# A change to a kernel

A Trainium2 kernel in Tile for eight cores. Each change is traced through the code before it is run; then its result is given, and at the end why.

## The inputs

From the reference program:

~~~python
D_MODEL = 1024
BATCH = 1
SEQ = 512
DEPTH = 1
PLE_DIM = 256
GLA_HEADS = 4
GLA_DK = D_MODEL // 8
GLA_DV = D_MODEL // 4
GLA_GATE_RANK = 16
GLA_GATE_TAU = 16.0
GLA_CHUNK = 64
MOBA_HEADS = 8
MOBA_DH = D_MODEL // 8
MOBA_BLOCK = 256
MOBA_TOPK = 3
MOBA_QCHUNK = 32
D_FF = 4 * D_MODEL
EPS = 1e-6
IN_SPLITS = (
    GLA_HEADS * GLA_DK,
    GLA_HEADS * GLA_DK,
    GLA_HEADS * GLA_DV,
    GLA_GATE_RANK,
    GLA_HEADS * GLA_DV,
    MOBA_HEADS * MOBA_DH,
    MOBA_HEADS * MOBA_DH,
    MOBA_HEADS * MOBA_DH,
    D_MODEL,
    D_MODEL,
)
N_IN = sum(IN_SPLITS)
kernel_name = 'hybrid_gla_moba_gated_block'
_drawn_inputs = setup_float32
def setup_float32(seed: int = 0) -> dict:
    key = jax.random.key(0)
    ks = jax.random.split(key, 20)
    def nrm(k, shape, fan_in, scale=1.0):
        return jax.random.normal(k, shape, jnp.float32) * (scale * fan_in ** -0.5)
    def gain(k, shape):
        return 1.0 + 0.05 * jax.random.normal(k, shape, jnp.float32)
    return {
        'x': jax.random.normal(ks[0], (BATCH, SEQ, D_MODEL), jnp.float32),
        'p': jax.random.normal(ks[1], (DEPTH, BATCH, SEQ, PLE_DIM), jnp.float32),
        'norm_mix': gain(ks[2], (DEPTH, D_MODEL)),
        'w_in': nrm(ks[3], (DEPTH, D_MODEL, N_IN), D_MODEL),
        'gla_gate_w2': nrm(ks[4], (DEPTH, GLA_GATE_RANK, GLA_HEADS * GLA_DK), GLA_GATE_RANK),
        'gla_gate_b': 0.1 * jax.random.normal(ks[5], (DEPTH, GLA_HEADS * GLA_DK), jnp.float32),
        'gla_out_norm': gain(ks[6], (DEPTH, GLA_HEADS, GLA_DV)),
        'moba_q_norm': gain(ks[7], (DEPTH, MOBA_DH)),
        'moba_k_norm': gain(ks[8], (DEPTH, MOBA_DH)),
        'w_branch_a': nrm(ks[9], (DEPTH, GLA_HEADS * GLA_DV, D_MODEL), GLA_HEADS * GLA_DV),
        'w_branch_b': nrm(ks[10], (DEPTH, MOBA_HEADS * MOBA_DH, D_MODEL), MOBA_HEADS * MOBA_DH),
        'w_out': nrm(ks[11], (DEPTH, D_MODEL, D_MODEL), D_MODEL, 0.5),
        'norm_mlp': gain(ks[12], (DEPTH, D_MODEL)),
        'w_up': nrm(ks[13], (DEPTH, D_MODEL, D_FF), D_MODEL),
        'w_down': nrm(ks[14], (DEPTH, D_FF, D_MODEL), D_FF, 0.5),
        'norm_ple': gain(ks[15], (DEPTH, D_MODEL)),
        'w_ple_gate': nrm(ks[16], (DEPTH, D_MODEL, D_MODEL), D_MODEL),
        'w_ple': nrm(ks[17], (DEPTH, PLE_DIM, D_MODEL), PLE_DIM, 0.5),
    }
def setup_float32(seed=0):
    import zlib
    import numpy as np
    out = dict(_drawn_inputs(seed))
    spreads = {}
    factors = {'norm_mix': 3.034,
     'gla_gate_w2': 3.316,
     'gla_gate_b': 7.771,
     'gla_out_norm': 6.732,
     'moba_q_norm': 8.0,
     'moba_k_norm': 8.0,
     'norm_ple': 200.0,
     'norm_mlp': 7.497,
     'p': 5.672,
     'w_ple_gate': 8.0,
     'w_ple': 5.676}
    for name, (base, spread) in spreads.items():
        noise = np.random.default_rng([zlib.crc32(name.encode()), seed]).standard_normal(out[name].shape)
        drawn = base * np.exp(spread * noise) if base else spread * noise
        out[name] = __import__('jax').numpy.asarray(drawn.astype(out[name].dtype))
    for name, factor in factors.items():
        out[name] = (out[name] * factor).astype(out[name].dtype)
    return out
def setup_inputs():
    return {k: jnp.asarray(v).astype(jnp.bfloat16) for k, v in setup_float32(0).items()}
~~~

## The kernel

This version passes the check below. Parts that the changes do not touch are left out, as marked.

~~~python
from contextlib import ExitStack
import numpy as np
from concourse import mybir
import concourse.bass as bass
BF = mybir.dt.bfloat16
FH = mybir.dt.float16
F32 = mybir.dt.float32
AF = mybir.ActivationFunctionType
ALU = mybir.AluOpType
C8 = ("core_a", "core_b", "hbm")
EPS = 1e-6
PLE_SCALE = 2.0 ** -5
DOWN = ((0, 1), (2, 3), (4, 5), (6,), (7,))
def input_shard_spec():
    return {
# ... lines 16 to 22 stand in the diff
    }
def kernel(tc, ins, outs):
# ... lines 25 to 31 stand in the diff
    def after(later, earlier, why):
# ... lines 33 to 40 stand in the diff
            return pool.tile(shape, dt, name=name, tag=tag, bufs=nbufs.get(tag, bufs))
        def bank(shape=None, dt=F32):
            return pp.tile(shape or [128, 512], dt, name="bank", tag="bank", bufs=8)
        S.preload_act_table_set("natural_log_exp_and_others")
        ident = sb([128, 128], BF, "ident")
        G.memset(ident[:], 1.0)
        G.affine_select(out=ident[:], in_=ident[:], compare_op=ALU.is_equal, fill=0.0, base=0, pattern=[[-1, 128]], channel_multiplier=1)
        ones = sb([128, 128], BF, "ones")
        V.memset(ones[:], 1.0)
        x = ins["x"][0]
        vecm = sb([8, 128], BF, "vecm")
        xt = [sb([128, 1024], BF, f"xt{t}") for t in range(4)]
        for t in range(4):
            nc.sync.dma_start(out=xt[t][:], in_=x[t * 128:(t + 1) * 128, :])
            if t == 0:
                nc.sync.dma_start(out=vecm[:], in_=ins["norm_mix"].rearrange("o (k p) -> (o k) p", p=128))
# ... lines 57 to 79 stand in the diff
        def paced(t, src):
            d = nc.sync.dma_start(out=t, in_=src)
            if len(chain) >= 3:
                after(d, chain[-3], "pace")
            if chain:
                nosync(d, chain[-1], "order")
            chain.append(d)
# ... lines 87 to 92 stand in the diff
        po = sb([64, 256], BF, "po")
        nc.sync.dma_start(out=po[:], in_=ins["p"][0, 0])
        xo = sb([64, 1024], BF, "xo")
        nc.sync.dma_start(out=xo[:], in_=x[bass.ds(pid * 64, 64), :])
        def wfull(name, key, kt, cols, split):
            t = sb([128, kt, cols], BF, name)
            src = ins[key][0].rearrange("(k p) c -> p k c", p=128)
# ... lines 100 to 112 stand in the diff
            src = ins[nme]
            src = src[:, :] if len(src.shape) == 2 else src[0]
            G.dma_start(out=vec[r0:r0 + n, :], in_=src.rearrange("o (k p) -> (o k) p", p=128))
        def const(v, name):
            t = sb([128, 1], F32, name)
            V.memset(t[:], v)
            return t
        c_eps = const(EPS, "c_eps")
        c_one = const(1.0, "c_one")
        c_ple = const(float(np.log(0.5 / PLE_SCALE)), "c_ple")
        smask = sb([128, 4, 64], F32, "smask")
        G.memset(smask[:], 1.0)
        G.memset(smask[:, :, 0:1], 0.0)
        gmask = sb([128, 128], BF, "gmask")
        G.memset(gmask[:], 1.0)
        G.affine_select(out=gmask[:], in_=gmask[:], compare_op=ALU.is_ge, fill=0.0, base=0, pattern=[[1, 128]], channel_multiplier=-1)
# ... lines 129 to 143 stand in the diff
            def exchange(dst, src, kind):
                nd = len(dst.shape)
                fl = {3: lambda a: a[:], 4: lambda a: a[:].rearrange("p r a t -> p r (a t)")}
                d = fl[nd](dst)
                s = sem[id(dst)]
                if kind == "a2a":
                    cc.remote_dma_broadcast_einops(d, fl[len(src.shape)](src), remote_sem=s, rearrange="R p S f -> S p R f")
                else:
                    cc.remote_dma_broadcast_einops(d, src, remote_sem=s, repeat="R p f -> S p R f")
                cc.wait_inc(s, 16, acquire=[dst[:]])
            def send_half(i, u):
                us = slice(u * 64, u * 64 + 64)
                s = s_f[i * 2 + u]
                cc.remote_dma_broadcast_einops(rf[i][us], fo[i][us], remote_sem=s, repeat="R p f -> S p R f")
                cc.wait_inc(s, 16, acquire=[rf[i][us]])
            eng = {mybir.EngineType.PE, mybir.EngineType.Activation, mybir.EngineType.DVE}
            ctx.enter_context(tc.manual_schedule(engines=eng))
            pwarm = bank([128, 128])
            def warm(n):
                for i in range(n):
                    T.matmul(pwarm[:], ones[:], ones[:], start=True, stop=True)
            warm(21)
            identh = sb([128, 128], FH, "identh")
            V.tensor_copy(identh[:], ident[:])
            ss = [sb([128, 1], F32, f"ss{t}") for t in range(4)]
            hT = [sb([128, 4, 512], FH, f"hT{i}") for i in range(2)]
            gmix = sb([128, 8], F32, "gmix")
            junk = [sb([128, 1024], BF, "junk", 2) for t in range(4)]
            def ss_act(t):
                S.activation(junk[t][:], xt[t][:], AF.Square, accum_out=ss[t][:])
            def ss_vec(t, e):
                e.scalar_tensor_tensor(out=junk[t][:], in0=xt[t][:], scalar=1.0, in1=xt[t][:], op0=ALU.mult, op1=ALU.mult, accum_out=ss[t][:])
            pvm = bank([128, 8], BF)
            T.transpose(pvm[:], vecm[:], ident[0:8, 0:8])
            V.tensor_copy(gmix[:], pvm[:])
            ss_act(0)
            for t in range(4):
                pt = [bank([128, 4, 128], BF) for i in range(2)]
                for k in range(8):
                    T.transpose(pt[k // 4][:, k % 4, :], xt[t][:, k * 128:(k + 1) * 128], ident[:])
                tsl = slice(t * 128, (t + 1) * 128)
                for i in range(2):
                    if i == 0 or t == 0:
                        V.tensor_tensor(out=hT[i][:, :, tsl], in0=pt[i][:], in1=gmix[:, i * 4:i * 4 + 4].unsqueeze(2).to_broadcast([128, 4, 128]), op=ALU.mult)
                    else:
                        for k in range(4):
                            S.activation(hT[i][:, k, tsl], pt[i][:, k, :], AF.Identity, scale=gmix[:, 4 + k:5 + k])
# ... lines 191 to 195 left out
            r1 = sb([128, 4], F32, "r1")
            r2 = sb([128, 4], F32, "r2")
            ms = sb([128, 4], F32, "ms")
            for t in range(4):
                V.tensor_scalar(out=ms[:, t:t + 1], in0=ss[t][:], scalar1=1.0 / 1024, scalar2=EPS, op0=ALU.mult, op1=ALU.add)
            S.activation(lnms[:], ms[:], AF.Ln)
            S.activation(r1[:], lnms[:], AF.Exp, scale=-0.5)
            S.activation(r2[:], lnms[:], AF.Exp, scale=-1.0)
            De = sb([128, 4, 128], BF, "De")
            Dr = sb([128, 4, 128], FH, "Dr")
            for t in range(4):
                G.tensor_scalar(out=De[:, t, :], in0=ident[:], scalar1=ms[:, t:t + 1], scalar2=128 * EPS, op0=ALU.mult, op1=ALU.mult)
            for t in range(4):
# ... lines 209 to 214 stand in the diff
                    T.matmul(tile[:], w[:, k, :], hk(k), start=(k == 0), stop=(k == 7))
                    if fill and k in fill:
                        fill[k]()
                return tile
            def sumsq(sq):
                p = bank()
                T.matmul(p[:], ones[:], sq[:], start=True, stop=False, skip_group_check=True)
# ... lines 222 to 266 stand in the diff
                S.activation(rk[:], p[:], AF.Ln, scale=1.0 / 128)
                S.activation(rk[:], rk[:], AF.Exp, scale=-0.5)
            for k in range(4, 8):
# ... lines 270 to 321 stand in the diff
                T.matmul(psc[:, 0:w], qn[:, i * 128:(i + 1) * 128], kn[:, 0:w], start=True, stop=True)
                V.tensor_tensor_reduce(out=sc[i][:, 0:w], in0=psc[:, 0:w], in1=bias[:, 384 - i * 128:512], scale=1.0, scalar=3e38, op0=ALU.add, op1=ALU.min, accum_out=nmx[i][:])
                S.activation(P[i][:, 0:w], sc[i][:, 0:w], AF.Exp, bias=nmx[i][:], scale=-1.0, accum_out=rsum[i][:])
            def inv(i):
# ... lines 326 to 363 stand in the diff
                    T.matmul(prb[:, t * 128:(t + 1) * 128], ones[:], Dr[:, t, :], start=True, stop=True)
                S.copy(rB[:], prb[:])
            def f_PT(i):
                ppt = bank()
                for j in range(i + 1):
# ... lines 369 to 437 stand in the diff
            S.activation(tgb[:], gb[:], AF.Tanh, scale=0.5)
            S.preload_act_table_set("natural_log_exp_and_others")
            pvl = bank([128, 16], BF)
            T.transpose(pvl[:], vecl[:], ident[0:16, 0:16])
            vl = sb([128, 16], F32, "vl")
            V.tensor_copy(vl[:], pvl[:])
            V.tensor_scalar(out=vl[:, 0:8], in0=vl[:, 0:8], scalar1=0.5, scalar2=None, op0=ALU.mult)
            V.tensor_scalar(out=vl[:, 8:16], in0=vl[:, 8:16], scalar1=PLE_SCALE, scalar2=None, op0=ALU.mult)
            ident2 = sb([128, 128], BF, "ident2")
            V.tensor_scalar(out=ident2[:], in0=ident[:], scalar1=2.0, scalar2=None, op0=ALU.mult)
            identf = sb([128, 128], F32, "identf")
            V.tensor_copy(identf[:], ident[:])
            pyb = bank()
# ... lines 451 to 472 stand in the diff
            x1 = sb([128, 8, 64], F32, "x1")
            x1g = [sb([128, 2, 64], FH, f"x1g{i}") for i in range(4)]
            sq1 = sb([128, 8, 64], BF, "sq1")
            for q, kh in ((0, 0), (1, 0), (0, 1), (1, 1), (2, 0), (2, 1), (3, 0), (3, 1)):
# ... lines 477 to 483 stand in the diff
                    exchange(rh[q], x1g[q][:].rearrange("p k t -> p (k t)"), "ag")
                    S.activation(sq1[:, hs, :], px1[q][:], AF.Square, scale=0.5)
                    S.mul(x1[:, hs, :], px1[q][:], 0.5)
            pn = bank([128, 64])
            for k in range(8):
                T.matmul(pn[:], ones[:], sq1[:, k, :], start=(k == 0), stop=(k == 7))
            rm = sb([128, 64], F32, "rm")
            V.tensor_scalar(out=rm[:], in0=pn[:], scalar1=1.0 / 1024, scalar2=EPS, op0=ALU.mult, op1=ALU.add)
            x1s = sb([128, 2, 64], F32, "x1s")
            V.tensor_tensor(out=x1s[:], in0=x1[:, 6:8, :], in1=rm[:].unsqueeze(1).to_broadcast([128, 2, 64]), op=ALU.mult)
            rmi = V.reciprocal(rm[:], rm[:])
            x1l = sb([128, 6, 64], F32, "x1l")
            G.tensor_tensor(out=x1l[:], in0=x1[:, 0:6, :], in1=vl[:, 8:14].unsqueeze(2).to_broadcast([128, 6, 64]), op=ALU.mult)
            rmg = sb([128, 8, 64], F32, "rmg")
            V.tensor_tensor(out=rmg[:], in0=rm[:].unsqueeze(1).to_broadcast([128, 8, 64]), in1=vl[:, 8:16].unsqueeze(2).to_broadcast([128, 8, 64]), op=ALU.mult)
            wd, wd_dmas = wfull("wd", "w_down", 4, 1024, 2)
            after(wd_dmas[0], rmi, "exchange first")
            wpl, _ = wfull("wpl", "w_ple", 2, 1024, 1)
            wpg, _ = wfull("wpg", "w_ple_gate", 8, 1024, 4)
            poT = sb([128, 2, 64], BF, "poT")
            ppo = bank([128, 128], BF)
            for k in range(2):
                T.transpose(ppo[:, k * 64:(k + 1) * 64], po[:, k * 128:(k + 1) * 128], ident[0:64, 0:64])
            V.tensor_copy(poT[:], ppo[:].rearrange("p (k t) -> p k t", k=2))
            pw = sb([128, 512], F32, "pw")
            pds = {}
            def embed():
                ppw = bank()
                for k in range(2):
                    for u in range(2):
                        T.matmul(ppw[u * 64:(u + 1) * 64, :], poT[:, k, :], wpl[:, k, u * 512:(u + 1) * 512], start=(k == 0), stop=(k == 1))
                S.mul(pw[:], ppw[:], 0.5)
                for c in (3, 4):
                    pds[c] = bank([128, 1, 64])
                    T.matmul(pds[c][:, 0, :], identf[:], x1s[:, c - 3, :], start=True, stop=False, skip_group_check=True)
            aT = sb([128, 4, 512], BF, "aT")
            pu = [bank() for f in range(4)]
            for q in range(4):
                for f in range(4):
                    for k in range(2):
                        T.matmul(pu[f][:], wu[:, q * 2 + k, f * 128:(f + 1) * 128], rh[q][:, :, k, :], start=(q == 0 and k == 0), stop=(q == 3 and k == 1))
                    if q == 3:
                        rl = sb([128, 512], FH, "rl", 2)
                        S.activation(rl[:], pu[f][:], AF.Relu)
                        V.tensor_mul(aT[:, f, :], rl[:], rl[:])
            x2b = sb([128, 8, 64], FH, "x2b")
            x2g = sb([128, 8, 64], FH, "x2g")
            sq2 = sb([128, 8, 64], BF, "sq2")
            sd = [sb([128, 8, len(ms_), 64], BF, f"sd{i}") for i, ms_ in enumerate(DOWN)]
            def down(c):
                n = len(DOWN[c])
                if c == 4:
                    for h in range(2):
                        pt = bank([128, 256])
# ... lines 538 to 540 left out
                else:
                    pt = [bank() for i in range(n)]
# ... lines 543 to 552 left out
            def reduce(c):
# ... lines 554 to 563 left out
                else:
                    t1 = sb([128, 2, 64], F32, "t1")
                    t2 = sb([128, 2, 64], F32, "t2")
# ... lines 567 to 618 left out
            base = sb([128, 512], F32, "base")
# ... lines 620 to 622 left out
            for i in range(2):
                hh = slice(i * 256, (i + 1) * 256)
                tg = sb([128, 256], F32, "tg", 2)
# ... lines 626 to 634 left out
~~~

## The check

Each version is built for the chip and then run in the instruction-level simulator with its race detector on. The run must end, and the outputs must be finite and agree with the reference within bounds. A version can fail by a data race, a semaphore race, a deadlock, NaN or inf, wrong values, a read of memory that it has not written, or a refusal by the build. The simulator fills memory that was never written with NaN and refuses most reads of bytes that still belong to an earlier tile. Tile gives a tile its slot at its first write; tiles of one tag take their slots in the order in which the code first writes them, while other ready work may be reordered; a deadlock over slots is found when the kernel is built.

## Change 1, to the kernel above

~~~diff
--- before.py
+++ after.py
@@ -16,7 +16,8 @@
         "p": (None, None, C8, None),
         "gla_gate_w2": (None, None, ("core_a", "core_b")),
         "gla_gate_b": (None, ("core_a", "core_b")),
-        "gla_out_norm": (None, ("core_a", "core_b"), "hbm"),
+        "gla_out_norm": (None, ("core_a", "core_b"), None),
+        "w_branch_a": (None, None, C8),
         "w_branch_b": (None, None, C8),
         "w_up": (None, None, C8),
         "w_down": (None, C8, None),
@@ -25,7 +26,7 @@
     nc = tc.nc
     V, S, G, T = nc.vector, nc.scalar, nc.gpsimd, nc.tensor
     out = outs[0]
-    pid = nc.sync.partition_id()
+    pid = nc.partition_id()
     def nosync(later, earlier, why):
         tc.add_manual_dep(later.ins if hasattr(later, "ins") else later, (earlier.ins if hasattr(earlier, "ins") else earlier).name,
                           mybir.DependencyInfo(mybir.DependencyClass.NoSync, mybir.DependencyReason.DATA), reason=why)
@@ -33,8 +34,8 @@
         tc.add_manual_dep(later.ins if hasattr(later, "ins") else later, (earlier.ins if hasattr(earlier, "ins") else earlier).name,
                           mybir.DependencyInfo(mybir.DependencyClass.Sync, mybir.DependencyReason.DATA), reason=why)
     with tc.sbuf_pool(name="sb", bufs=1) as pool, tc.psum_pool(name="ps", bufs=1) as pp:
-        shared = dict(x1="wgk", pw="wmk", base="wmq", sc="junk", th="rqk", rl="sq", tg="P", y1="silu", y="tgb", xoT="wgr",
-                      x1l="wga", t1="enb0", t2="enb1", x1s="eb0", x1g0="kdT0", x1g1="kdT1", x1g2="qdT0", x1g3="qdT1", rmg="wgb", x2b="az0", x2g="az1", sq1="mz0", sq2="mz1", oan="cz0", r4="cz1", sg0="sq", sg1="sq", aT="hT0", sd0="xt0", sd1="xt1", sd2="xt2", sd3="xt3")
+        shared = dict(x1="wgk", pw="wmk", base="wmq", sc="junk", rl="sq", tg="P", xoT="wgr",
+                      x1l="wga", rmg="wgb", aT="hT0", sd0="xt0", sd1="xt1", sd2="xt2", sd3="xt3", x2b="kn", x2g="qn", sq1="sqo", oe="rqk", ol="rqk")
         nbufs = dict(PT=4, junk=2, rqk=2, gx=2, sq=2, P=4)
         def sb(shape, dt, name, bufs=1):
             tag = shared.get(name, name)
@@ -57,23 +58,22 @@
         w_in = ins["w_in"][0].rearrange("(k p) c -> p k c", p=128)
         hq = pid // 2
         wlr = sb([128, 8, 16], BF, "wlr")
-        wv = sb([128, 8, 256], BF, "wv")
-        def wblk(name, off, by):
-            t = sb([128, 8, 128], BF, name)
-            nc.sync.dma_start(out=t[:], in_=w_in[:, :, bass.ds(by * 128 + off, 128)])
+        def wblk(name, off, by, n=128):
+            t = sb([128, 8, n], BF, name)
+            nc.sync.dma_start(out=t[:], in_=w_in[:, :, bass.ds(by * n + off, n)])
             return t
-        slopes = np.repeat((2.0 ** (-np.arange(1, 9, dtype=np.float64)))[:, None], 128, axis=1).astype(np.float32)
-        slope_t = nc.inline_tensor(slopes, name="slopes_c")
-        slope = sb([128, 1], F32, "slope")
+        per_core = np.stack([2.0 ** (-np.arange(1, 9, dtype=np.float64)), np.arange(8) % 2], axis=1)
+        slope_t = nc.inline_tensor(np.repeat(per_core[:, None, :], 128, axis=1).astype(np.float32), name="slopes_c")
+        slope = sb([128, 2], F32, "slope")
         nc.sync.dma_start(out=wlr[:], in_=w_in[:, :, 2048:2064])
         wmk = wblk("wmk", 4112, pid)
         wmq = wblk("wmq", 3088, pid)
-        nc.sync.dma_start(out=slope[:], in_=slope_t[bass.ds(pid, 1), :].rearrange("o p -> p o"))
+        nc.sync.dma_start(out=slope[:], in_=slope_t[bass.ds(pid, 1), :, :].rearrange("o p c -> p (o c)"))
         wgk = wblk("wgk", 512, hq)
         wgq = wblk("wgq", 0, hq)
-        nc.sync.dma_start(out=wv[:, :, 0:128], in_=w_in[:, :, bass.ds(pid * 128 + 1024, 128)])
-        wgr = wblk("wgr", 2064, pid)
-        nc.sync.dma_start(out=wv[:, :, 128:256], in_=w_in[:, :, bass.ds(pid * 128 + 5136, 128)])
+        wgv = wblk("wgv", 1024, hq, 256)
+        wgr = wblk("wgr", 2064, hq, 256)
+        wmv = wblk("wmv", 5136, pid)
         wga = wblk("wga", 6160, pid)
         wgb = wblk("wgb", 7184, pid)
         chain = []
@@ -87,6 +87,8 @@
             return d
         wb = sb([128, 8, 128], BF, "wb")
         paced(wb[:], ins["w_branch_b"][0].rearrange("(k p) c -> p k c", p=128))
+        wa = sb([128, 8, 128], BF, "wa")
+        paced(wa[:], ins["w_branch_a"][0].rearrange("(k p) c -> p k c", p=128))
         vecl = sb([16, 128], BF, "vecl")
         for i, nme in enumerate(("norm_mlp", "norm_ple")):
             nc.sync.dma_start(out=vecl[i * 8:i * 8 + 8, :], in_=ins[nme].rearrange("o (k p) -> (o k) p", p=128))
@@ -100,13 +102,13 @@
             n = kt // split
             ds = [paced(t[:, i * n:(i + 1) * n, :], src[:, i * n:(i + 1) * n, :]) for i in range(split)]
             return t, ds
-        wa, _ = wfull("wa", "w_branch_a", 8, 1024, 4)
         wo = sb([128, 8, 1024], BF, "wo")
         wo_src = ins["w_out"][0].rearrange("(k p) c -> p k c", p=128)
-        paced(wo[:, 0:4, :], wo_src[:, 0:4, :])
+        paced(wo[:, 0:2, :], wo_src[:, 0:2, :])
+        paced(wo[:, 2:4, :], wo_src[:, 2:4, :])
         paced(wo[:, 4:6, :], wo_src[:, 4:6, :])
-        vec = sb([4, 128], BF, "vec")
-        rows = [("gla_gate_b", 0, 1), ("moba_q_norm", 1, 1), ("moba_k_norm", 2, 1), ("gla_out_norm", 3, 1)]
+        vec = sb([5, 128], BF, "vec")
+        rows = [("gla_gate_b", 0, 1), ("moba_q_norm", 1, 1), ("moba_k_norm", 2, 1), ("gla_out_norm", 3, 2)]
         w2 = sb([16, 128], BF, "w2")
         G.dma_start(out=w2[:], in_=ins["gla_gate_w2"][0])
         for nme, r0, n in rows:
@@ -129,15 +131,16 @@
         G.affine_select(out=gmask[:, 64:128], in_=gmask[:, 64:128], compare_op=ALU.is_ge, fill=0.0, base=-64, pattern=[[0, 64]], channel_multiplier=1)
         bias = sb([128, 512], F32, "bias")
         G.iota(bias[:], pattern=[[1, 512]], base=-384, channel_multiplier=-1, allow_small_or_imprecise_dtypes=True)
-        G.tensor_scalar(out=bias[:], in0=bias[:], scalar1=slope[:], scalar2=-1.0, op0=ALU.mult, op1=ALU.mult)
+        G.tensor_scalar(out=bias[:], in0=bias[:], scalar1=slope[:, 0:1], scalar2=-1.0, op0=ALU.mult, op1=ALU.mult)
         G.affine_select(out=bias[:], in_=bias[:], compare_op=ALU.is_ge, fill=1e30, base=384, pattern=[[-1, 512]], channel_multiplier=1)
-        ra = sb([128, 8, 2, 64], BF, "ra")
+        rs = sb([128, 8, 256], BF, "rs")
+        ra = [sb([128, 8, 256], FH, f"ra{i}") for i in range(2)]
         rb = [sb([128, 8, 256], FH, f"rb{i}") for i in range(2)]
-        rg = [sb([128, 8, 64], FH, f"rg{i}") for i in range(2)]
+        ry = sb([128, 8, 64], FH, "ry")
         rh = [sb([128, 8, 2, 64], FH, f"rh{i}") for i in range(4)]
         rd = [sb([128, 8, len(ms_), 64], BF, f"rd{i}") for i, ms_ in enumerate(DOWN)]
         rf = [sb([128, 8, 256], BF, f"rf{i}") for i in range(2)]
-        recv = [ra] + rb + rg + rh + rd + rf
+        recv = [rs] + ra + rb + [ry] + rh + rd + rf
         with tc.collective(replica_groups=[list(range(8))], shared_outs=[t[:] for t in recv], sems=len(recv) + 2) as cc, ExitStack() as ctx:
             sem = {id(t): s for t, s in zip(recv[:-2], cc.sems)}
             s_f = cc.sems[len(recv) - 2:]
@@ -209,6 +212,11 @@
                 G.tensor_scalar(out=Dr[:, t, :], in0=identh[:], scalar1=r1[:, t:t + 1], scalar2=1.0, op0=ALU.mult, op1=ALU.mult)
             def hk(k):
                 return hT[k // 4][:, k % 4, :]
+            zt = pid % 2
+            def ho(k, t=None):
+                return hT[k // 4][:, k % 4, bass.ds(zt * 256, 256) if t is None else bass.ds(zt * 256 + t * 128, 128)]
+            def own(a, n):
+                return a[:, bass.ds(zt * n, n)]
             def proj(w, tile=None, fill=None):
                 tile = tile if tile is not None else bank()
                 for k in range(8):
@@ -222,45 +230,43 @@
                 for t in range(4):
                     T.matmul(p[:, t * 128:(t + 1) * 128], ones[:], De[:, t, :], start=False, stop=True, skip_group_check=True)
                 return p
-            gl = sb([128, 4, 16], FH, "gl")
-            glrT = sb([16, 512], FH, "glrT")
-            vc = sb([128, 4], F32, "vc")
+            gl = sb([128, 2, 16], FH, "gl")
+            glrT = sb([16, 256], FH, "glrT")
+            vc = sb([128, 5], F32, "vc")
             rk = sb([128, 512], F32, "rqk", 2)
             rq = sb([128, 512], F32, "rqk", 2)
             kn = sb([128, 512], FH, "kn")
             qn = sb([128, 512], FH, "qn")
-            az = [sb([128, 256], F32, f"az{h}") for h in range(2)]
-            mz = [sb([128, 256], F32, f"mz{h}") for h in range(2)]
-            cz = [sb([128, 256], F32, f"cz{h}") for h in range(2)]
+            az = sb([128, 256], F32, "az")
+            mz = sb([128, 256], F32, "mz")
+            cz = sb([128, 256], F32, "cz")
             nqg = sb([128, 1], F32, "nqg")
             ngb = sb([128, 1], F32, "ngb")
             sqk = sb([128, 512], BF, "sq", 2)
             sqq = sb([128, 512], BF, "sq", 2)
-            hs = [slice(0, 256), slice(256, 512)]
             pmk = bank()
             for k in range(4):
                 T.matmul(pmk[:], wmk[:, k, :], hk(k), start=(k == 0), stop=False)
-            plr = bank([128, 4, 16])
-            for t in range(4):
+            plr = bank([128, 2, 16])
+            for t in range(2):
                 for k in range(8):
-                    T.matmul(plr[:, t, :], hk(k)[:, t * 128:(t + 1) * 128], wlr[:, k, :], start=(t == 0 and k == 0), stop=(k == 7), skip_group_check=True)
-            V.tensor_tensor(out=gl[:], in0=plr[:], in1=r1[:].unsqueeze(2).to_broadcast([128, 4, 16]), op=ALU.mult)
+                    T.matmul(plr[:, t, :], ho(k, t), wlr[:, k, :], start=(t == 0 and k == 0), stop=(k == 7), skip_group_check=True)
+            V.tensor_tensor(out=gl[:], in0=plr[:], in1=own(r1, 2).unsqueeze(2).to_broadcast([128, 2, 16]), op=ALU.mult)
             def f_glrT():
-                pglr = bank([16, 512], FH)
-                for t in range(4):
+                pglr = bank([16, 256], FH)
+                for t in range(2):
                     T.transpose(pglr[:, t * 128:(t + 1) * 128], gl[:, t, :], identh[:])
                 V.tensor_copy(glrT[:], pglr[:])
-                pv = bank([128, 4], BF)
-                T.transpose(pv[:], vec[:], ident[0:4, 0:4])
+                pv = bank([128, 5], BF)
+                T.transpose(pv[:], vec[:], ident[0:5, 0:5])
                 V.tensor_copy(vc[:], pv[:])
                 V.tensor_scalar(out=nqg[:], in0=vc[:, 1:2], scalar1=-1.0, scalar2=None, op0=ALU.mult)
                 V.tensor_scalar(out=ngb[:], in0=vc[:, 0:1], scalar1=-1.0, scalar2=None, op0=ALU.mult)
             def f_z():
-                pz = bank()
+                pz = bank([128, 256])
                 T.matmul(pz[:], w2[:], glrT[:], start=True, stop=True)
-                for h in range(2):
-                    V.tensor_scalar(out=mz[h][:], in0=pz[:, hs[h]], scalar1=vc[:, 0:1], scalar2=0.0, op0=ALU.add, op1=ALU.min)
-                    V.scalar_tensor_tensor(out=az[h][:], in0=mz[h][:], scalar=2.0, in1=pz[:, hs[h]], op0=ALU.mult, op1=ALU.subtract)
+                V.tensor_scalar(out=mz[:], in0=pz[:], scalar1=vc[:, 0:1], scalar2=0.0, op0=ALU.add, op1=ALU.min)
+                V.scalar_tensor_tensor(out=az[:], in0=mz[:], scalar=2.0, in1=pz[:], op0=ALU.mult, op1=ALU.subtract)
                 V.scalar_tensor_tensor(out=kn[:], in0=pmk[:], scalar=vc[:, 2:3], in1=rk[:], op0=ALU.mult, op1=ALU.mult)
             def f_ssk():
                 p = sumsq(sqk)
@@ -270,52 +276,59 @@
                 T.matmul(pmk[:], wmk[:, k, :], hk(k), start=False, stop=(k == 7))
             S.activation(sqk[:], pmk[:], AF.Square)
             pmq = proj(wmq, fill={1: f_glrT, 2: f_ssk, 4: f_z})
-            for h in range(2):
-                S.activation(az[h][:], az[h][:], AF.Exp, bias=ngb[:])
-                S.activation(az[h][:], az[h][:], AF.Ln, bias=c_one[:])
-                V.tensor_sub(mz[h][:], mz[h][:], az[h][:])
-                V.tensor_tensor_scan(out=cz[h][:], data0=smask[:].rearrange("p a b -> p (a b)"), data1=mz[h][:], initial=0.0, op0=ALU.mult, op1=ALU.add)
-                if h == 0:
-                    S.activation(sqq[:], pmq[:], AF.Square)
-            eb = [sb([128, 256], F32, f"eb{h}") for h in range(2)]
-            enb = [sb([128, 256], F32, f"enb{h}") for h in range(2)]
-            dec = sb([128, 8], F32, "dec")
-            kdT = [sb([128, 256], BF, f"kdT{h}") for h in range(2)]
-            qdT = [sb([128, 256], BF, f"qdT{h}") for h in range(2)]
-            qd2 = sb([128, 8, 64], BF, "qd2")
-            def decays(h):
-                S.activation(enb[h][:], cz[h][:], AF.Exp, scale=-1.0 / 16)
-                S.activation(eb[h][:], cz[h][:], AF.Exp, scale=1.0 / 16)
-                S.activation(dec[:, 4 * h:4 * h + 4], cz[h][:].rearrange("p (n c) -> p n c", c=64)[:, :, 63], AF.Exp, scale=1.0 / 16)
-            def f_ssq():
-                p = sumsq(sqq)
-                decays(0)
-                S.activation(rq[:], p[:], AF.Ln)
-                S.activation(rq[:], rq[:], AF.Exp, scale=-0.5)
-                decays(1)
-            pk = proj(wgk, fill={4: f_ssq})
-            V.tensor_mul(kdT[0][:], pk[:, hs[0]], enb[0][:])
+            S.activation(az[:], az[:], AF.Exp, bias=ngb[:])
+            S.activation(az[:], az[:], AF.Ln, bias=c_one[:])
+            V.tensor_sub(mz[:], mz[:], az[:])
+            V.tensor_tensor_scan(out=cz[:], data0=smask[:].rearrange("p a b -> p (a b)"), data1=mz[:], initial=0.0, op0=ALU.mult, op1=ALU.add)
+            S.activation(sqq[:], pmq[:], AF.Square)
+            eb = sb([128, 256], F32, "eb")
+            enb = sb([128, 256], F32, "enb")
+            dec = sb([128, 4], F32, "dec")
+            dcum = sb([128, 4], F32, "dcum")
+            V.memset(dcum[:, 0:1], 1.0)
+            kdT = sb([128, 256], BF, "kdT")
+            qdT = sb([128, 256], BF, "qdT")
+            qd2 = sb([128, 4, 64], BF, "qd2")
+            qc = sb([128, 4, 64], BF, "qc")
+            def proj_own(w):
+                tile = bank([128, 256])
+                for k in range(8):
+                    T.matmul(tile[:], w[:, k, :], ho(k), start=(k == 0), stop=(k == 7))
+                return tile
+            pk = proj_own(wgk)
+            pssq = sumsq(sqq)
+            S.activation(enb[:], cz[:], AF.Exp, scale=-1.0 / 16)
+            S.activation(eb[:], cz[:], AF.Exp, scale=1.0 / 16)
+            S.activation(dec[:], cz[:].rearrange("p (n c) -> p n c", c=64)[:, :, 63], AF.Exp, scale=1.0 / 16)
+            S.activation(rq[:], pssq[:], AF.Ln)
+            S.activation(rq[:], rq[:], AF.Exp, scale=-0.5)
+            V.tensor_mul(kdT[:], pk[:], enb[:])
+            pq = proj_own(wgq)
+            V.scalar_tensor_tensor(out=qdT[:], in0=pq[:], scalar=128.0 ** -0.5, in1=eb[:], op0=ALU.mult, op1=ALU.mult)
             V.scalar_tensor_tensor(out=qn[:], in0=pmq[:], scalar=nqg[:], in1=rq[:], op0=ALU.mult, op1=ALU.mult)
-            V.tensor_mul(kdT[1][:], pk[:, hs[1]], enb[1][:])
-            pq = proj(wgq)
-            for h in range(2):
-                V.scalar_tensor_tensor(out=qdT[h][:], in0=pq[:, hs[h]], scalar=128.0 ** -0.5, in1=eb[h][:], op0=ALU.mult, op1=ALU.mult)
-            G.tensor_tensor(out=qd2[:, 1:4, :], in0=qdT[0][:, 64:256].rearrange("p (n c) -> p n c", c=64), in1=dec[:, 0:3].unsqueeze(2).to_broadcast([128, 3, 64]), op=ALU.mult)
-            G.tensor_tensor(out=qd2[:, 4:8, :], in0=qdT[1][:].rearrange("p (n c) -> p n c", c=64), in1=dec[:, 3:7].unsqueeze(2).to_broadcast([128, 4, 64]), op=ALU.mult)
-            vt = [sb([128, 4, 128], FH, f"vt{i}") for i in range(2)]
-            def vproj(pt, half, t):
+            V.tensor_tensor_scan(out=dcum[:, 1:4], data0=dec[:, 0:3], data1=smask[:, 0:3, 0], initial=1.0, op0=ALU.mult, op1=ALU.add)
+            qdc = qdT[:].rearrange("p (n c) -> p n c", c=64)
+            G.tensor_tensor(out=qd2[:, 1:4, :], in0=qdc[:, 1:4, :], in1=dec[:, 0:3].unsqueeze(2).to_broadcast([128, 3, 64]), op=ALU.mult)
+            G.tensor_tensor(out=qc[:], in0=qdc, in1=dcum[:].unsqueeze(2).to_broadcast([128, 4, 64]), op=ALU.mult)
+            vt0 = sb([128, 2, 256], FH, "vt0")
+            vt1 = sb([128, 4, 128], FH, "vt1")
+            def gproj(pt, t):
                 for k in range(8):
-                    T.matmul(pt[:, t, :], hk(k)[:, t * 128:(t + 1) * 128], wv[:, k, half * 128:(half + 1) * 128], start=(t == 0 and k == 0), stop=(k == 7), skip_group_check=True)
+                    T.matmul(pt[:, t, :], ho(k, t), wgv[:, k, :], start=(t == 0 and k == 0), stop=(k == 7), skip_group_check=True)
+            def mproj(pt, t):
+                for k in range(8):
+                    T.matmul(pt[:, t, :], hk(k)[:, t * 128:(t + 1) * 128], wmv[:, k, :], start=(t == 0 and k == 0), stop=(k == 7), skip_group_check=True)
             P = [sb([128, 512], BF, "P", 4) for i in range(4)]
             rsum = [sb([128, 1], F32, "rsum", 4) for i in range(4)]
             dgp = [sb([128, 128], BF, "dgp", 4) for i in range(4)]
             nmx = [sb([128, 1], F32, "nmx", 4) for i in range(4)]
             sc = [sb([128, 512], F32, "sc", 2) for i in range(4)]
             PT = [sb([128, 512], BF, "PT", 4) for i in range(4)]
-            R = [sb([128, 128], BF, f"R{n}") for n in range(7)]
-            AT = sb([128, 4, 128], BF, "AT")
+            R = [sb([128, 256], BF, f"R{n}") for n in range(4)]
+            AT = sb([128, 2, 128], BF, "AT")
+            sS = sb([128, 256], BF, "sS")
             rB = sb([128, 512], F32, "rB")
-            kd = sb([128, 4, 128], BF, "kd")
+            kd = sb([128, 2, 128], BF, "kd")
             def scores(i):
                 w = (i + 1) * 128
                 psc = bank()
@@ -326,38 +339,38 @@
                 V.reciprocal(rsum[i][:], rsum[i][:])
                 G.tensor_scalar(out=dgp[i][:], in0=ident[:], scalar1=rsum[i][:], scalar2=1.0, op0=ALU.mult, op1=ALU.mult)
             def f_kdT():
-                pkt = bank([128, 512], BF)
-                for t in range(4):
-                    T.transpose(pkt[:, t * 128:(t + 1) * 128], kdT[t // 2][:, (t % 2) * 128:(t % 2 + 1) * 128], ident[:])
-                S.copy(kd[:], pkt[:].rearrange("p (t c) -> p t c", t=4))
+                pkt = bank([128, 256], BF)
+                for t in range(2):
+                    T.transpose(pkt[:, t * 128:(t + 1) * 128], kdT[:, t * 128:(t + 1) * 128], ident[:])
+                S.copy(kd[:], pkt[:].rearrange("p (t c) -> p t c", t=2))
             def f_A():
-                pA = bank()
-                for t in range(4):
-                    o = slice((t % 2) * 128, (t % 2 + 1) * 128)
-                    T.matmul(pA[:, t * 128:(t + 1) * 128], kdT[t // 2][:, o], qdT[t // 2][:, o], start=True, stop=True)
-                V.tensor_tensor(out=AT[:], in0=pA[:].rearrange("p (t c) -> p t c", t=4), in1=gmask[:].unsqueeze(1).to_broadcast([128, 4, 128]), op=ALU.mult)
-            pgv = bank([128, 4, 128])
-            vproj(pgv, 0, 0)
-            vproj(pgv, 0, 1)
+                pA = bank([128, 256])
+                for t in range(2):
+                    o = slice(t * 128, (t + 1) * 128)
+                    T.matmul(pA[:, o], kdT[:, o], qdT[:, o], start=True, stop=True)
+                V.tensor_tensor(out=AT[:], in0=pA[:].rearrange("p (t c) -> p t c", t=2), in1=gmask[:].unsqueeze(1).to_broadcast([128, 2, 128]), op=ALU.mult)
+            pgv = bank([128, 2, 256])
+            gproj(pgv, 0)
             f_kdT()
             scores(0)
             scores(1)
+            gproj(pgv, 1)
+            V.tensor_tensor(out=vt0[:], in0=pgv[:], in1=own(r2, 2).unsqueeze(2).to_broadcast([128, 2, 256]), op=ALU.mult)
             scores(2)
-            vproj(pgv, 0, 2)
             scores(3)
-            vproj(pgv, 0, 3)
-            V.tensor_tensor(out=vt[0][:], in0=pgv[:], in1=r2[:].unsqueeze(2).to_broadcast([128, 4, 128]), op=ALU.mult)
             def f_kv():
                 pkv = [bank(), bank()]
-                for n in range(7):
+                for n in range(4):
                     t, o = n // 2, (n % 2) * 64
-                    T.matmul(pkv[n % 2][:, t * 128:(t + 1) * 128], kd[o:o + 64, t, :], vt[0][o:o + 64, t, :], start=True, stop=True)
-                V.tensor_copy(R[0][:], pkv[0][:, 0:128])
-                for n in range(1, 7):
+                    T.matmul(pkv[n % 2][:, t * 256:(t + 1) * 256], kd[o:o + 64, t, :], vt0[o:o + 64, t, :], start=True, stop=True)
+                V.tensor_copy(R[0][:], pkv[0][:, 0:256])
+                for n in range(1, 4):
                     t = n // 2
-                    if n < 5:
-                        inv(n - 1)
-                    V.scalar_tensor_tensor(out=R[n][:], in0=R[n - 1][:], scalar=dec[:, n - 1:n], in1=pkv[n % 2][:, t * 128:(t + 1) * 128], op0=ALU.mult, op1=ALU.add)
+                    V.scalar_tensor_tensor(out=R[n][:], in0=R[n - 1][:], scalar=dec[:, n - 1:n], in1=pkv[n % 2][:, t * 256:(t + 1) * 256], op0=ALU.mult, op1=ALU.add)
+                V.tensor_scalar(out=sS[:], in0=R[3][:], scalar1=dec[:, 3:4], scalar2=None, op0=ALU.mult)
+                exchange(rs, sS[:], "ag")
+                for n in range(4):
+                    inv(n)
             def f_rB():
                 prb = bank()
                 for t in range(4):
@@ -369,69 +382,81 @@
                     T.matmul(ppt[:, j * 128:(j + 1) * 128], P[i][:, j * 128:(j + 1) * 128], dgp[i][:], start=True, stop=True)
                 w = (i + 1) * 128
                 S.copy(PT[i][:, 0:w], ppt[:, 0:w])
-            S.preload_act_table_set("exp_and_others")
-            pgr = proj(wgr, fill={0: f_A, 3: f_kv, 5: f_rB})
-            gx = sb([128, 512], F32, "gx", 2)
-            V.tensor_mul(gx[:], pgr[:], rB[:])
+            pgr = bank([128, 2, 256])
+            fill = {(0, 0): f_A, (0, 4): f_kv, (1, 0): f_rB}
+            for i in range(2):
+                for k in range(8):
+                    T.matmul(pgr[:, i, :], wgr[:, k, i * 128:(i + 1) * 128], ho(k), start=(i == 0 and k == 0), stop=(k == 7), skip_group_check=True)
+                    if (i, k) in fill:
+                        fill[i, k]()
+            gx = sb([128, 2, 256], F32, "gx", 2)
+            V.tensor_tensor(out=gx[:], in0=pgr[:], in1=own(rB, 256).unsqueeze(1).to_broadcast([128, 2, 256]), op=ALU.mult)
             pmv = bank([128, 4, 128])
-            vproj(pmv, 1, 0)
+            mproj(pmv, 0)
+            mproj(pmv, 1)
             f_PT(0)
             f_PT(1)
-            vproj(pmv, 1, 1)
+            mproj(pmv, 2)
             f_PT(2)
-            th = sb([128, 512], F32, "th")
-            S.activation(th[:], gx[:], AF.Tanh, scale=0.5)
-            silu = sb([128, 512], FH, "silu")
-            V.scalar_tensor_tensor(out=silu[:], in0=th[:], scalar=1.0, in1=gx[:], op0=ALU.add, op1=ALU.mult)
-            vproj(pmv, 1, 2)
-            po_a = bank()
-            for t in range(4):
-                T.matmul(po_a[:, t * 128:(t + 1) * 128], vt[0][:, t, :], AT[:, t, :], start=(t == 0), stop=False, skip_group_check=True)
-            for n in range(1, 8):
-                T.matmul(po_a[:, n * 64:(n + 1) * 64], R[n - 1][:], qd2[:, n, :], start=False, stop=(n == 7), skip_group_check=True)
-            sa = sb([128, 8, 2, 64], BF, "sa")
-            sqo = sb([128, 512], BF, "sqo")
-            S.activation(sqo[:], po_a[:], AF.Square)
+            mproj(pmv, 3)
             f_PT(3)
-            vproj(pmv, 1, 3)
-            V.tensor_tensor(out=vt[1][:], in0=pmv[:], in1=r1[:].unsqueeze(2).to_broadcast([128, 4, 128]), op=ALU.mult)
-            pso = sumsq(sqo)
-            S.copy(sa[:, :, 1, :], pso[:].rearrange("p (r t) -> p r t", t=64))
-            hog = sb([128, 1], F32, "hog")
-            V.tensor_scalar(out=hog[:], in0=vc[:, 3:4], scalar1=0.5, scalar2=None, op0=ALU.mult)
-            V.scalar_tensor_tensor(out=sa[:, :, 0, :], in0=po_a[:].rearrange("p (r t) -> p r t", t=64), scalar=hog[:],
-                                   in1=silu[:].rearrange("p (r t) -> p r t", t=64), op0=ALU.mult, op1=ALU.mult)
-            exchange(ra, sa, "a2a")
+            V.tensor_tensor(out=vt1[:], in0=pmv[:], in1=r1[:].unsqueeze(2).to_broadcast([128, 4, 128]), op=ALU.mult)
+            oe = sb([128, 2, 256], F32, "oe")
+            silu = sb([128, 2, 256], F32, "silu")
+            S.activation(oe[:], gx[:], AF.Exp, scale=-1.0)
+            S.activation(oe[:], oe[:], AF.Ln, bias=c_one[:])
+            pga = bank()
+            for k in range(4):
+                T.matmul(pga[:], wga[:, k, :], hk(k), start=(k == 0), stop=False)
             sbb = [sb([128, 256], FH, f"sbb{i}") for i in range(2)]
             for h in range(2):
                 po_b = bank([128, 256])
                 for i in (2 * h, 2 * h + 1):
                     o = slice((i % 2) * 128, (i % 2 + 1) * 128)
                     for j in range(i + 1):
-                        T.matmul(po_b[:, o], vt[1][:, j, :], PT[i][:, j * 128:(j + 1) * 128], start=(j == 0), stop=(j == i))
-                lastb = V.tensor_copy(sbb[h][:], po_b[:])
+                        T.matmul(po_b[:, o], vt1[:, j, :], PT[i][:, j * 128:(j + 1) * 128], start=(j == 0), stop=(j == i))
+                V.tensor_copy(sbb[h][:], po_b[:])
                 exchange(rb[h], sbb[h][:], "ag")
+            Sin = sb([128, 256], BF, "Sin")
+            V.tensor_scalar(out=Sin[:], in0=rs[:, bass.ds(hq * 2, 1), :].rearrange("p o c -> p (o c)"), scalar1=slope[:, 1:2], scalar2=None, op0=ALU.mult)
+            po_a = bank([128, 2, 256])
+            for i in range(2):
+                o = slice(i * 128, (i + 1) * 128)
+                for t in range(2):
+                    T.matmul(po_a[:, i, t * 128:(t + 1) * 128], vt0[:, t, o], AT[:, t, :], start=(i == 0 and t == 0), stop=False, skip_group_check=True)
+                for n in range(1, 4):
+                    T.matmul(po_a[:, i, n * 64:(n + 1) * 64], R[n - 1][:, o], qd2[:, n, :], start=False, stop=False, skip_group_check=True)
+            for i in range(2):
+                T.matmul(po_a[:, i, :], Sin[:, i * 128:(i + 1) * 128], qc[:].rearrange("p n c -> p (n c)"), start=False, stop=True, skip_group_check=True)
+            sqo = sb([128, 2, 256], BF, "sqo")
+            S.activation(sqo[:], po_a[:], AF.Square)
+            for k in range(4, 8):
+                T.matmul(pga[:], wga[:, k, :], hk(k), start=False, stop=(k == 7))
+            pso = bank([128, 256])
+            for i in range(2):
+                T.matmul(pso[:], ones[:], sqo[:, i, :], start=(i == 0), stop=False, skip_group_check=True)
+            for i in range(2):
+                T.matmul(pso[:], ones[:], own(De, 2), start=False, stop=(i == 1), skip_group_check=True)
+            r4 = sb([128, 256], F32, "r4")
+            S.activation(r4[:], pso[:], AF.Ln, scale=1.0 / 256)
+            S.activation(r4[:], r4[:], AF.Exp, scale=-0.5)
+            S.activation(oe[:], oe[:], AF.Exp, scale=-1.0)
+            S.preload_act_table_set("exp_and_others")
+            V.tensor_mul(silu[:], oe[:], gx[:])
+            V.tensor_tensor(out=silu[:], in0=silu[:], in1=r4[:].unsqueeze(1).to_broadcast([128, 2, 256]), op=ALU.mult)
+            sa = [sb([128, 256], FH, f"sa{i}") for i in range(2)]
+            for i in range(2):
+                lasta = V.scalar_tensor_tensor(out=sa[i][:], in0=po_a[:, i, :], scalar=vc[:, 3 + i:4 + i], in1=silu[:, i, :], op0=ALU.mult, op1=ALU.mult)
+                exchange(ra[i], sa[i][:], "ag")
             d = paced(wo[:, 6:8, :], wo_src[:, 6:8, :])
-            after(d, lastb, "exchange first")
+            after(d, lasta, "exchange first")
             wu = sb([128, 8, 512], BF, "wu")
             wu_src = ins["w_up"][0].rearrange("(k p) c -> p k c", p=128)
-            paced(wu[:, 0:4, :], wu_src[:, 0:4, :])
-            sg = [sb([128, 8, 64], FH, f"sg{i}") for i in range(2)]
-            pga = proj(wga)
             ga = sb([128, 512], F32, "gx", 2)
             V.tensor_mul(ga[:], pga[:], rB[:])
-            S.preload_act_table_set("natural_log_exp_and_others")
-            rap = ra[:].rearrange("p (h z) a t -> p h z a t", z=2)
-            r4 = sb([128, 4, 64], F32, "r4")
-            V.tensor_tensor(out=r4[:], in0=rap[:, :, 0, 1, :], in1=rap[:, :, 1, 1, :], op=ALU.add)
-            S.activation(r4[:], r4[:], AF.Ln, scale=1.0 / 256)
-            S.activation(r4[:], r4[:], AF.Exp, scale=-0.5)
-            S.preload_act_table_set("exp_and_others")
-            S.activation(sg[0][:], ga[:].rearrange("p (r t) -> p r t", t=64), AF.Tanh, scale=0.5)
-            exchange(rg[0], sg[0], "a2a")
             pgb = proj(wgb)
-            oan = sb([128, 4, 2, 64], FH, "oan")
-            V.tensor_tensor(out=oan[:], in0=rap[:, :, :, 0, :], in1=r4[:].unsqueeze(2).to_broadcast([128, 4, 2, 64]), op=ALU.mult)
+            tga = sb([128, 512], FH, "tga")
+            S.activation(tga[:], ga[:], AF.Tanh, scale=0.5)
             gb = sb([128, 512], F32, "gx", 2)
             V.tensor_mul(gb[:], pgb[:], rB[:])
             tgb = sb([128, 512], FH, "tgb")
@@ -451,22 +476,24 @@
             for i in range(2):
                 for r in range(8):
                     T.matmul(pyb[:, i * 256:(i + 1) * 256], wb[:, r, :], rb[i][:, r, :], start=(i == 0 and r == 0), stop=(r == 7), skip_group_check=True)
-            lastg = V.scalar_tensor_tensor(out=sg[1][:], in0=tgb[:].rearrange("p (r t) -> p r t", t=64), scalar=1.0,
-                                   in1=pyb[:].rearrange("p (r t) -> p r t", t=64), op0=ALU.add, op1=ALU.mult)
-            exchange(rg[1], sg[1], "a2a")
-            d = paced(wu[:, 4:8, :], wu_src[:, 4:8, :])
-            after(d, lastg, "exchange first")
-            y1 = sb([128, 8, 64], FH, "y1")
-            y = sb([128, 8, 64], FH, "y")
-            for hf in range(2):
-                pya = bank([128, 4, 64])
-                for j in range(4):
-                    jj = hf * 4 + j
-                    for r in range(8):
-                        T.matmul(pya[:, j, :], wa[:, r, jj * 128:(jj + 1) * 128], oan[:, r // 2, r % 2, :], start=(r == 0), stop=(r == 7))
-                hs = slice(hf * 4, hf * 4 + 4)
-                V.scalar_tensor_tensor(out=y1[:, hs, :], in0=rg[0][:, hs, :], scalar=1.0, in1=pya[:], op0=ALU.add, op1=ALU.mult)
-                V.tensor_add(y[:, hs, :], y1[:, hs, :], rg[1][:, hs, :])
+            yb = sb([128, 512], F32, "yb")
+            V.scalar_tensor_tensor(out=yb[:], in0=tgb[:], scalar=1.0, in1=pyb[:], op0=ALU.add, op1=ALU.mult)
+            ya = sb([128, 512], F32, "ya")
+            sy = sb([128, 8, 64], FH, "sy")
+            pya = [bank([128, 256]) for z in range(2)]
+            for i in range(2):
+                for z in range(2):
+                    for h in range(4):
+                        T.matmul(pya[z][:], wa[:, h * 2 + i, :], ra[i][:, 2 * h + z, :], start=(i == 0 and h == 0), stop=(i == 1 and h == 3))
+            for z in range(2):
+                zs = slice(z * 256, z * 256 + 256)
+                V.scalar_tensor_tensor(out=ya[:, zs], in0=tga[:, zs], scalar=1.0, in1=pya[z][:], op0=ALU.add, op1=ALU.mult)
+                lastg = V.tensor_add(sy[:, 4 * z:4 * z + 4, :].rearrange("p r t -> p (r t)"), ya[:, zs], yb[:, zs])
+            exchange(ry, sy, "a2a")
+            for q in range(4):
+                d = paced(wu[:, 2 * q:2 * q + 2, :], wu_src[:, 2 * q:2 * q + 2, :])
+                if q == 0:
+                    after(d, lastg, "exchange first")
             px1 = [bank([128, 2, 64]) for i in range(4)]
             for m in range(8):
                 T.matmul(px1[m // 2][:, m % 2, :], xo[:, m * 128:(m + 1) * 128], ident2[0:64, 0:64], start=(m % 2 == 0), stop=False, skip_group_check=True)
@@ -477,7 +504,7 @@
                 for k in range(kh * 4, kh * 4 + 4):
                     for m in range(2):
                         mc = (q * 2 + m) * 128
-                        T.matmul(px1[q][:, m, :], wo[:, k, mc:mc + 128], y[:, k, :], start=False, stop=(k == 7), skip_group_check=True)
+                        T.matmul(px1[q][:, m, :], wo[:, k, mc:mc + 128], ry[:, k, :], start=False, stop=(k == 7), skip_group_check=True)
                 if kh == 1:
                     hs = slice(q * 2, q * 2 + 2)
                     V.tensor_tensor(out=x1g[q][:], in0=px1[q][:], in1=vl[:, hs].unsqueeze(2).to_broadcast([128, 2, 64]), op=ALU.mult)
~~~

### Trace

1. Hunks in order.
- Shard spec: `gla_out_norm` loses its "hbm" split; `w_branch_a` becomes `(None, None, C8)`.
- `pid = nc.partition_id()` replaces the sync-only call.
- `shared`: many aliases dropped; new `x2b="kn"`, `x2g="qn"`, `sq1="sqo"`, `oe="rqk"`.
- Weights: `wgv` [128,8,256], `wgr` 256 wide, `wmv`; `slope` gains a second column; `wa` [128,8,128]; `vec` 5 rows.
- Receive buffers: `rs`, two `ra`, one `ry`.
- GLA now runs on 256 own tokens per core, with helpers `ho` and `own`.
- State exchange `sS` -> `rs`, then `Sin`, `po_a`, `r4`, `silu` by Exp/Ln, `sa[i]` -> `ra[i]`.
- Branch output is a column shard `sy`, sent by a2a to `ry`; `wo` reads `ry`.

2. Core mapping. `hq = pid // 2`, `zt = pid % 2`. Core 5 has head 2, tokens 256..511. `gla_gate_b` is split over core_a and core_b, 512/128 = 4 pieces, one per head, and `gla_out_norm` now uses the same split, giving [1,1,256]. `src[0]` is [1,256], rearranged to [2,128], which fills `vec[3:5]`. Column offsets: v at 1024 + hq*256, r at 2064 + hq*256, MoBA v at 512+512+1024+16+1024+1024+1024 = 5136. All match `IN_SPLITS`.

3. `vec` transposed gives `pv` [128,5] in bf16, an odd count. The Trainium skill's PSUM page says the last slot is paired with zero and the next half-word is zeroed. That half-word is outside the five columns and the bank is the tile's own, so `vc` is right. `vc[:, 3 + i:4 + i]` stays within 5.

4. `slope_t` is [8,128,2]; slice [1,128,2] becomes [128,2] with column 0 the slope and column 1 the parity. `bias` uses `slope[:, 0:1]`, `Sin` uses `slope[:, 1:2]`. The merge `(o c)` has o of size 1, so it names two adjacent values.

5. Are dynamic operands legal on PE, DVE and ACT? `pid` is now taken on `nc`, not only on sync; `ho` steps inside the free dimension, starts at 0 or 256 elements, plus 128 for t = 1, and keeps dim 0 as partitions. `own(De, 2)` is [128,2,128] against a `pso` of 256 columns, equal counts. `own(r1, 2)` covers columns 0..1 or 2..3 of 4. In bounds.

6. Gate. `gl` -> `pglr` [16,256] -> `pz` [128,256]. `mz = min(z,0)`; `az = 2mz - pz`, then Exp with `ngb` gives exp(-|z|); the difference is log-sigmoid. `smask` flattens to 256, equal to `mz`. `dec` has 4 chunk ends. `dcum[:, 0:1]` is memset to 1; the scan has data1 `smask[:, 0:3, 0]`, zeros from `G.memset(smask[:, :, 0:1], 0.0)`, so `dcum` = 1, d0, d0d1, d0d1d2. All four columns are written before `qc` reads them.

7. `qd2[:, 0]` is never written. Readers use `for n in range(1, 4)`, so it is never read. `qc` writes all four chunks.

8. State. `R[0]` = kv0; `R[n] = dec[n-1] R[n-1] + kv_n`. First trip n=1 reads `pkv[1][:, 0:256]`; last, n=3, reads `pkv[1][:, 256:512]`. Does the second `start=True` in a bank lose the first? It clears bits, not data, and the first group is finished. Row halves 0-63 and 64-127 go to separate banks, so two row tiles never share one. `sS = dec3 * R3` is the true state after 256 tokens.

9. `exchange(rs, sS[:], "ag")`: rs [128,8,256], so `fl[3]`. Each core reads slot `hq * 2`, the even core of its head. For core 5 that is slot 4. Even cores multiply by 0, and the slot holds finite data after `wait_inc(s, 16, acquire=[dst[:]])`. Odd cores add `Sin` times `qc`, the query decayed from token 256. The send precedes every use of the remote state and depends on local work only, so no cycle between cores.

10. Semaphores. `recv` counts 1+2+2+1+4+5+2 = 17; `sems` = 19; `recv[:-2]` takes 15 and `s_f` begins at index 15, four semaphores for `i * 2 + u`. No sharing.

11. `po_a` fills one bank (2x256 fp32 = 2 KiB). Only (i=0,t=0) starts. Others find clear bits on first touch and overwrite; n=1..3 and `Sin` add. `pgv` and `pgr` use the same pattern. `pga` is split k 0..3 then 4..7 in its own bank, so starts elsewhere do not clear it.

12. Norm. `De` sums to 128*EPS*ms per token; adding it twice gives 256*EPS*ms, and Ln scales by 1/256. The missing q factor r1 is thereby normalised; `vt0` takes r2 for k and v. `silu = exp(-ln(1+exp(-gx))) * gx` needs no 0.5, and the old `hog` factor is gone. gx has a spread near 3, so exp(-gx) stays far from overflow. `rsum` and `rB` keep their writers.

13. Tables: Exp, Ln and Square run before `S.preload_act_table_set("exp_and_others")`, which now stands after the last Exp of `oe`; `tga` and `tgb` Tanh follow. `f_rB` and `f_PT` copies are fillers in every set. Closed.

14. Branch output. `ra[i][:, 2 * h + z, :]` is head h, half z, channel half i; `wa[:, h * 2 + i, :]` is rows h*256+i*128. `pya[z]` starts at (i=0,h=0), stops at (1,3), one bank each. `ya[:, zs]` with `tga[:, zs]` matches tokens. `sy[:, 4z:4z+4]` covers all eight 64-token blocks; a2a gives `ry[:, R, :]`, columns R*128.., matching `wo[:, k]`. The factor 2 is kept by `ident2`.

15. Tags. `rqk` has 2 slots: rk, rq, then oe. oe takes rk's slot, whose last reader `kn` is earlier. `x2b`/`x2g` take kn and qn after the scores. `sq1` [128,8,64] bf16 equals `sqo` at 1024 B, last read by `pso`. `aT` on hT0: last reader `pgb`. `x1l` on wga: `pga` is finished. Three `gx` users over 2 slots: gb waits for gx, last read by the silu multiply, earlier on DVE.

16. Banks. Around `pgr`: pgr, pA, two pkv, prb make five, beside the banks of the last two `scores` until DVE has read them. Around `pso`: pga, po_b, po_a, pso. pya (2), pyb and px1 (4) make seven; pyb and pya are read by DVE without needing px1, so they free regardless. No slot cycle.

17. Space. Shrinking: `wa` -14336 and halved GLA tiles about -9 KiB. Growing: receive buffers +9216, weights +4096, ya/yb +4096, and unaliased tiles. Net about +3 KiB; the total cannot be formed with lines left out.

18. Pacing. `wo[:, 6:8]` waits on `lasta` and the first `wu` on `lastg`; both are DVE work independent of those loads. The earlier `wo` quarters cover 0:2, 2:4, 4:6. `pu` uses `wu` slices 0..7, all loaded. PSUM operands: each DVE instruction has one PSUM tensor; GpSimd sees only SBUF (`qdT`, `dcum`, `dec`).

19. No fault is found. The riskiest new access is `rs[:, bass.ds(hq * 2, 1), :]`, closed by `cc.wait_inc(s, 16, acquire=[dst[:]])` and the zero factor on even cores. What remains is builder treatment of dynamic operands and SBUF space. The forecast is a pass.

Verdict before the run: it passes the check (chance of passing: 80 in 100).

### Result

The version was refused by the build.

~~~text
ValueError: Not enough space for pool "sb" with 209.96875 kb per partition, max_allocated=0 in MemoryType.SB. There was 207.8740234375 kb per partition left
Pool allocated at kernel.py:45
~~~

## Trying a fix

The message asks 209.96875 KiB per partition for pool "sb", where 207.8740234375 KiB is left: 215008 against 212863 bytes, 2145 too many. The change gives `ya` and `yb`, both [128, 512] F32, tags of their own, 2048 bytes each, and step 17 left the total open. At least 2145 bytes must go, so one of them is not enough. `wmk` and `wmq` are [128, 8, 128] BF, also 2048 bytes, and their last readers, the `pmk` and `pmq` matmuls, stand long before `yb` and `ya`. Their later tenants `pw` and `base` are first written after the `lastg` adds have read both tiles. Placing `ya` on `wmk` and `yb` on `wmq` frees 4096 bytes without enlarging a slot. Tiles needed across the exchanges stay where they are.

~~~diff
--- before.py
+++ after.py
@@ -36,5 +36,5 @@
     with tc.sbuf_pool(name="sb", bufs=1) as pool, tc.psum_pool(name="ps", bufs=1) as pp:
         shared = dict(x1="wgk", pw="wmk", base="wmq", sc="junk", rl="sq", tg="P", xoT="wgr",
-                      x1l="wga", rmg="wgb", aT="hT0", sd0="xt0", sd1="xt1", sd2="xt2", sd3="xt3", x2b="kn", x2g="qn", sq1="sqo", oe="rqk", ol="rqk")
+                      x1l="wga", rmg="wgb", aT="hT0", sd0="xt0", sd1="xt1", sd2="xt2", sd3="xt3", x2b="kn", x2g="qn", sq1="sqo", oe="rqk", ol="rqk", ya="wmk", yb="wmq")
         nbufs = dict(PT=4, junk=2, rqk=2, gx=2, sq=2, P=4)
         def sb(shape, dt, name, bufs=1):
~~~

The pool falls to 210912 bytes, 205.96875 KiB, which leaves 1951 bytes under the limit. Each shared slot passes from a weight to `ya` or `yb` and then to `pw` or `base`; every handover waits only on earlier PE or DVE work, so no slot cycle arises. The left-out lines that write `base` likely keep this order. The remaining risk is a fault hidden behind the refusal, chiefly in the operands at an offset from `pid` or in the new exchanges. Chance of passing: 83 in 100.

The patched version passed the check.

The run confirms that the pool fits with `ya` on `wmk` and `yb` on `wmq`; the patched version was not run on a chip. The patch cures the fault for the check and keeps the change. Where `base` is first written was a guess at left-out lines. The code shows another place to mend: `r4` on `cz`, `sq2` on `mz` and `t1` on `enb` would free 2560 bytes.

## Why change 1 failed

The rule is that in a pool that stays open for the whole kernel, without `offset=`, every tag costs its largest tile times its bufs all that time, however short its tiles live; within such a pool a shared tag then turns a dead tile back into space. It comes from the slot allocator. By the printed shapes, padded to 32 bytes, the change adds 3264 bytes net, so the kernel before it needed 206.78125 KiB. What protected it was a margin of about 1.1 KiB, kept by aliases for short-lived tiles.

On a chip. The build refuses this version, so no program exists and nothing reaches a chip.

The trace in hindsight. Step 17 went wrong. Its net of "about +3 KiB" was right (3264 bytes), but it stopped at "the total cannot be formed with lines left out". A lower bound could be formed, and that is enough.

The printed tiles alone, one entry per tag times its bufs, come to 213920 bytes with 32-byte padding: for example 46080 for `recv`, 16384 each for `wo` and `wpg`, 8192 each for `wu`, `wd`, the two `hT` and the four `xt`. The Trainium skill's SBUF page leaves about 208 KiB, or 212992 bytes, after the descriptor scratch, so the printed part already exceeds it by 928. Tiles in omitted lines cannot lower it.

Step 15 checked that the aliases which remain are safe, but did not ask what the deleted ones, such as those of `r4`, `sq2`, `t1` and `t2`, had saved. Step 19 named space as an open risk and still forecast a pass.

To carry over. When a change drops slot aliases or adds or widens tiles in a kernel near the SBUF limit, add up the printed tiles per tag times bufs as a lower bound against roughly 208 KiB, since omitted lines cannot lower it.
